# A change to a kernel

A Trainium2 kernel in raw Bass. Each change is traced through the code before it is run; then its result is given, and at the end why.

## The inputs

From the reference program:

~~~python
D_MODEL = 1024
BATCH = 1
SEQ = 128
DEPTH = 2
DEC_BATCH = 1
DEC_SEQ = 128
PAST_LEN = 128
GRID_W = 64
N_EVEN = (DEPTH + 1) // 2
N_ODD = DEPTH // 2
HEAD_DIM = 64
NAT_HEADS = 8
NAT_WIN_H = 8
NAT_WIN_W = 16
DIFF_HEADS = 4
NAT_WIDTH = NAT_HEADS * HEAD_DIM
DIFF_WIDTH = DIFF_HEADS * 2 * HEAD_DIM
EVEN_IN = 3 * NAT_WIDTH + 3 * DIFF_WIDTH
EVEN_OUT = NAT_WIDTH + DIFF_WIDTH
ROPE_THETA = 10000.0
Q_BLOCK = 128
DN_HEADS = 8
DN_DK = 128
DN_DV = 128
DN_QK_WIDTH = DN_HEADS * DN_DK
DN_WIDTH = DN_HEADS * DN_DV
DN_CONV_CH = 2 * DN_QK_WIDTH + DN_WIDTH
DN_CONV = 3
DN_CHUNK = 64
ODD_IN = DN_CONV_CH + 4 * DN_HEADS + DN_WIDTH
N_EXPERTS = 16
N_GROUPS = 4
EXPERTS_PER_GROUP = N_EXPERTS // N_GROUPS
TOP_K = 2
EXPERT_FF = 512
ALPHA = (2 * DEPTH) ** 0.25
BETA = (8 * DEPTH) ** -0.25
EPS = 1e-5
kernel_name = 'nat_diffattn_deltanet_moe_diffusion_step'
F32 = jnp.float32
~~~

The reference program's inputs, by name, type and shape:

~~~text
x_prompt: float32 [1, 128, 1024]
x_sample: float32 [1, 128, 1024]
cache_nat_k: float32 [1, 1, 128, 8, 64]
cache_nat_v: float32 [1, 1, 128, 8, 64]
cache_diff_k: float32 [1, 1, 128, 4, 2, 64]
cache_diff_v: float32 [1, 1, 128, 4, 128]
state_delta: float32 [1, 1, 2, 8, 128, 128]
c: float32 [1, 1024]
c_ctx: float32 [1024]
w_in_even: float32 [1, 1024, 3072]
w_out_even: float32 [1, 1024, 1024]
nat_bias: float32 [1, 8, 15, 31]
diff_lam: float32 [1, 4, 64]
diff_subln: float32 [1, 128]
w_in_odd: float32 [1, 1024, 4128]
conv_odd: float32 [1, 3, 3072]
a_log_odd: float32 [1, 2, 8]
dt_bias_odd: float32 [1, 2, 8]
onorm_odd: float32 [1, 128]
w_out_odd: float32 [1, 1024, 1024]
ada_w: float32 [2, 1024, 6144]
ada_b: float32 [2, 6144]
ln_g: float32 [2, 2, 1024]
ln_b: float32 [2, 2, 1024]
router_w: float32 [1024, 16]
router_b: float32 [16]
moe_wg: float32 [2, 16, 1024, 512]
moe_wu: float32 [2, 16, 1024, 512]
moe_wd: float32 [2, 16, 512, 1024]
~~~

## The kernel

This version passes the check below. Parts that the changes do not touch are left out, as marked.

~~~python
from contextlib import ExitStack
import math
import concourse.bass as bass
from concourse import mybir
P = 128
D = 1024
KC = D // P
T = 256
SLOT = 4096
RING = 6
DEPTH = 2
N_EXP = 16
# ... lines 13 to 19 stand in the diff
FIXED = (14, 15)
UNITS = ((0,), (1,), (8, 9), (2,), (5,), (10, 11), (3,), (6,), (12, 13), (4,), (7,), (14, 15))
SEQ = [(r, m) for unit in UNITS for m in range(3) for r in unit]
# ... lines 23 to 25 left out
LEAN = [b for unit in UNITS for b in ([tuple((r, 0) for r in unit)] if len(unit) == 2 else
# ... lines 27 to 54 left out
def build_program(nc, slots, x_t, consts, even_consts, params, nat_kc, nat_vc, diff_kc, diff_vc, nat_bias, lam_in, state0,
                  y_out, nk_out, nv_out, dk_out, dv_out, st_out):
    ctx = ExitStack()
    with ctx:
        def sb(name, shape):
            return ctx.enter_context(nc.sbuf_tensor(name, shape, F32))
        ring = sb("ring", [P, RING, SLOT])
        res = sb("res", [P, KC, T])
        act_t = sb("act_t", [P, KC, T])
# ... lines 64 to 67 left out
        arena = sb("arena", [P, 17408])
        flags = ctx.enter_context(nc.sbuf_tensor("flags", [P, 3, N_EXP], mybir.dt.int32))
        rstd = sb("rstd", [P, T])[:, :]
        bank = [ctx.enter_context(nc.psum_tensor(f"bank{i}", [P, 512], F32)) for i in range(8)]
        def c_(name):
            a, b = CONST_W[name]
            return cst[:, a:b]
# ... lines 75 to 77 left out
        def p_(name):
            a, b = PARAM_W[name]
            return par[:, a:b]
        ident = c_("ident")
        sems = {}
        def S(name):
            if name not in sems:
                sems[name] = ctx.enter_context(nc.semaphore(name))
            return sems[name]
        slot_full = [S(f"slot_full{k}") for k in range(RING)]
        slot_free = [S(f"slot_free{k}") for k in range(RING)]
# ... lines 89 to 115 left out
        sp_x, sp_a, sp_b, g_tok, beta, nbeta, egc, kdec = (take(32) for _ in range(8))
        negA = take(16)
# ... lines 118 to 123 left out
        def ar(n, reset=False):
            if reset:
                a_at[0] = 0
            a_at[0] += n
            assert a_at[0] <= 17408, a_at[0]
            return arena[:, a_at[0] - n:a_at[0]]
# ... lines 130 to 135 left out
        bias = ar(1024).rearrange("p (h n) -> p h n", h=8)
# ... lines 137 to 162 left out
        dqkv = ar(6144, True).rearrange("p (s n) -> p s n", s=2)
        dgate = ar(2048).rearrange("p (s n) -> p s n", s=2)
        qk_t = ar(4096).rearrange("p (w s h n) -> p w s h n", w=2, s=2, h=HEADS)
        work_at = a_at[0]
        zpad = ar(3 * 260).rearrange("p (b s n) -> p b s n", b=3, s=2)
        conv_o = ar(3 * 256).rearrange("p (b s n) -> p b s n", b=3, s=2)
# ... lines 169 to 185 stand in the diff
        class Chain:
            def __init__(self, eng, name):
                self.eng, self.sem, self.n = eng, S(name), 0
            def link(self, ins):
                ins.then_inc(self.sem, 1)
                self.n += 1
                self.eng.wait_ge(self.sem, self.n)
# ... lines 193 to 195 left out
        def log_exp_table(act):
            act.add_instruction(mybir.InstLoadActFuncSet(name=nc.get_next_instruction_name(), act_func_set_id=6))
# ... lines 198 to 202 left out
        def at_ring(n0, off=0):
            return (n0 + off) % RING, (n0 + off) // RING
        def wait_slot(eng, n0, off=0, turns=None):
            k, t = at_ring(n0, off)
            if turns is None:
                eng.wait_ge(slot_full[k], 16 * (t + 1))
            else:
                eng.wait_ge(slot_full[k], turns * 16 + 16 * (t + 1))
            return k
        def ada_rows(pe, job, bk, stored=None):
            k, t = at_ring(ADA_SLOTS[job])
            pe.wait_ge(slot_full[k], 16 * (t + 1))
            if job >= 1:
                pe.wait_ge(S("ada_stored"), job if stored is None else stored)
# ... lines 217 to 222 left out
        def ada_copy(act, job, bk):
            act.wait_ge(S("ada_rows"), job + 1)
            act.activation(ada_rowbuf[:, job % 2, :], bk[:, :], ACT.Copy).then_inc(S("ada_copied"), 1)
            act.sem_inc(slot_free[at_ring(ADA_SLOTS[job])[0]], 1)
        def ada_columns(pe, job, bk):
            pe.wait_ge(S("ada_copied"), job + 1)
            for m in range(4):
                last = pe.matmul(bk[:, 2 * m:2 * m + 2], ada_rowbuf[:, job % 2, m * P:(m + 1) * P], p_("fold")[:, 0:2],
                                 start=True, stop=True)
            last.then_inc(S("ada_sums"), 1)
        def ada_store(dve, job, bk):
            dve.wait_ge(S("ada_sums"), job + 1)
            sl = slice(8 * job, 8 * job + 8)
            dve.tensor_tensor(mod[:, sl], bk[:, 0:8], p_("ada_b")[:, sl], ALU.add).then_inc(S("ada_stored"), 1)
        def fold_norm(dve, ch, site, l, j):
            sl = slice(site * 16, site * 16 + 16)
            shift, scale = (mod_v[:, l, j + i].rearrange("p c s -> p (c s)") for i in range(2))
# ... lines 240 to 264 left out
        def ln_act(act, ch, site):
# ... lines 266 to 278 left out
            if site < 3:
                act.wait_ge(S("ln_norm"), 2 * site + 2)
                for c in range(4, KC):
                    for s in range(2):
                        i = site * 16 + 2 * c + s
                        last = act.activation(act_t[:, c, s * P:(s + 1) * P], res[:, c, s * P:(s + 1) * P], ACT.Identity,
                                              scale=mod_g[:, i:i + 1], bias=mod_b[:, i:i + 1])
# ... lines 286 to 336 left out
        def transposes(pe, bk, srcs):
            for j, src in enumerate(srcs):
                last = pe.transpose(bk[:, j * P:(j + 1) * P], src, ident)
            return last
        def moe_pe(pe, layer, n0):
# ... lines 342 to 398 left out
            def down(parts):
# ... lines 400 to 404 left out
                for f in range(FC):
                    col = (f % 2) * P + (f // 2) * 64
# ... lines 407 to 515 left out
        def moe_dve(dve, ch, layer, n0):
# ... lines 517 to 639 left out
            def picks(plan, n):
                wide = 64 // len(plan[n])
                for s in range(2):
                    for e, (r, at) in enumerate(plan[n]):
                        col = 16 * s + r
# ... lines 645 to 649 left out
            def experts(plan):
# ... lines 651 to 661 left out
                if plan is LEAN:
                    dve.wait_ge(S("sel_ready"), 6 * L + 4)
                    dve.sem_inc(S("sel_ready"), 2)
                    dve.sem_inc(S("full_step"), 2)
            either(dve, L, ("he_ready", "gates_moved", "pick_ready"), experts)
            for b in range(4):
                if b < 2:
                    dve.wait_ge(S("moe_out"), b + 1 + 2 * L)
                dve.wait_ge(S("res_scaled"), 2 * KC * L + 2 * b + 2)
# ... lines 671 to 678 left out
        def moe_pool(pool, ch, layer):
            L = layer
            pool.wait_ge(S("flags_ready"), L + 1)
            def experts(plan):
                for n, parts in enumerate(plan):
                    if n == 0 or (n == 1 and plan is LEAN):
                        pool.sem_inc(S("xe_ready"), 1)
# ... lines 686 to 689 left out
                    for e, (r, j) in enumerate(parts):
                        at = pool.value_load(flags[0:1, 1, r:r + 1], min_val=0, max_val=2 * T + (2 * 64 if plan is LEAN else 0))
# ... lines 692 to 696 left out
        def out_pe(pe, layer, n0):
            for q in range(2):
                k = wait_slot(pe, n0, q)
# ... lines 700 to 707 left out
        def out_dve(dve, ch, layer, n0):
            for q in range(2):
                for b in range(2):
                    dve.wait_ge(S("mix_done"), 4 * layer + 2 * q + b + 1)
                    if layer == 1:
                        dve.wait_ge(S("res_scaled"), KC + 4 * q + 2 * b + 2)
# ... lines 714 to 718 left out
                                                            gate_col(layer, 2, c, s), r, ALU.mult, ALU.add)
                    last.then_inc(S("res_ready"), 1)
# ... lines 721 to 726 stand in the diff
            return ap.rearrange("p (h n) -> p h n", h=4)
        def mask4(ap):
            return ap.unsqueeze(1).to_broadcast([P, 4, P])
        def level_mask(name, lv):
            at = lv - 1 if name == "half" else lv
            return mask4(c_(name)[:, at * P:(at + 1) * P])
        def per_head(x, s, d, u):
            i = (s * 2 + d) * 8 + 4 * u
            return bcast(x[:, i:i + 4], P)
        def delta_pe(pe):
            def tr(i):
                pe.wait_ge(S("conv_done"), i + 1)
                if i >= 2:
                    pe.wait_ge(S("tok_copied"), i - 1)
                for s in range(2):
                    last = pe.transpose(bank[4 + i % 2][:, s * P:(s + 1) * P], conv_o[:, i % 3, s, :], ident)
                last.then_inc(S("tok_done"), 1)
            for i in range(24):
                k = wait_slot(pe, OIN0, 2 * (i // 4))
                if i >= 3:
                    pe.wait_ge(S("z_copied"), i - 2)
                w = ring[:, k, :].rearrange("p (c n) -> p c n", c=KC)
                for c in range(KC):
# ... lines 750 to 756 stand in the diff
                                             p_("w_ab")[:, c * 32:c * 32 + 32], start=(c == 0), stop=(c == KC - 1))
                    last.then_inc(S("ab_done"), 1)
                if i >= 2:
                    tr(i - 2)
                if i % 4 == 3:
# ... lines 762 to 824 stand in the diff
                        pe.wait_ge(S("xm_ready"), lev(s, lv, u))
                        for j in range(4):
                            last = pe.matmul(bank[4 * u][:, j * P:(j + 1) * P], w["LM"][:, j, :], decay[s][:, u, 0, j, :],
                                             start=True, stop=True)
                        last.then_inc(S("ly_done"), 1)
                    for u in range(2):
# ... lines 831 to 836 stand in the diff
                                pe.matmul(bank[4 * u + 2][:, j * P:(j + 1) * P], xtm, w["Y"][:, j, :], start=True, stop=True)
# ... lines 838 to 843 stand in the diff
                        pe.wait_ge(S("x_summed"), lev(s, LEVELS - 1, u))
                        for w_, bk in ((1, 0), (0, 2)):
# ... lines 846 to 894 left out
        def delta_act(act, ch):
            ab = ab_raw.rearrange("p (s n) -> p s n", s=2)
            for i in range(24):
# ... lines 898 to 902 left out
                act.activation(zpad[:, i % 3, :, 1:129], bank[i % 3][:, 0:T].rearrange("p (s n) -> p s n", s=2),
                               ACT.Copy).then_inc(S("z_copied"), 1)
                if i % 4 == 3:
                    act.sem_inc(slot_free[at_ring(OIN0, 2 * (i // 4))[0]], 1)
                if i % 4 == 0 and i >= 4:
                    ada_copy(act, ADA_MOE0 + i // 4 - 1, bank[6])
                if i >= 1:
                    act.wait_ge(S("conv_sum"), i)
                    act.activation(conv_o[:, (i - 1) % 3], conv_o[:, (i - 1) % 3], ACT.Silu).then_inc(S("conv_done"), 1)
                if 4 <= i < 20:
                    act.wait_ge(S("tok_copied"), i - 3)
                    for s in range(2):
                        h = s * 16 + i - 4
                        act.activation(square[:, s, :], dqkv[:, s, (i - 4) * P:(i - 3) * P], ACT.Square,
                                       accum_out=qk_ss[:, h:h + 1]).then_inc(S("qk_squares"), 1)
# ... lines 918 to 950 stand in the diff
            ev, kv = (x.rearrange("p (s d h) -> p s d h", s=2, d=2) for x in (egc, kdec))
            for i, (dst, d) in enumerate(((ev, 0), (ev, 1), (kv, 0), (kv, 1))):
                last = act.activation(dst[:, :, d, :], gs[:, i], ACT.Exp)
            last.then_inc(S("gsum_copied"), 1)
            def out_rms(s):
                act.wait_ge(S("o_ss"), s + 1)
# ... lines 957 to 975 stand in the diff
                        act.wait_ge(S("st_done"), u + 1)
# ... lines 977 to 982 stand in the diff
                    act.wait_ge(S("dot_done"), 2 * s + q + 1)
                    act.activation(act_t[:, 4 * q:4 * q + 4, s * P:(s + 1) * P],
                                   bank[2 * s + q][:, :].rearrange("p (h n) -> p h n", h=4), ACT.Copy,
                                   scale=p_("onorm")).then_inc(S("dot_copied"), 1)
            act.wait_ge(S("dot_copied"), 4)
            act.sem_inc(S("dot_banks_free"), 1)
        def delta_pool(pool, ch):
            pool.memset(zpad, 0.0).then_inc(S("pad_zero"), 1)
            def masked_forward(s, u):
                pool.tensor_tensor(sets[u]["LM"], mask4(c_(DIRS[0][0])), per_head(g_tok, s, 0, u), ALU.mult)\
                    .then_inc(S("gm_forward"), 1)
            pool.wait_ge(S("g_ready"), 1)
            for u in range(2):
                masked_forward(0, u)
            for s in range(2):
                for u in range(2):
                    pool.wait_ge(S("dt_ready"), 4 * s + 2 * u + 1)
                    pool.tensor_tensor(decay[s][:, u, 0], decay[s][:, u, 0], mask4(c_(DIRS[0][0])), ALU.mult)\
                        .then_inc(S("dtm_ready"), 1)
                for u in range(2):
                    w = sets[u]
                    pool.wait_ge(S("lt_masked"), 2 * s + u + 1)
                    pool.tensor_tensor(w["XT"], w["XT"], mask4(ident), ALU.add).then_inc(S("xt0_ready"), 1)
                for lv in range(1, LEVELS):
                    for u in range(2):
                        w = sets[u]
                        if lv >= 2:
                            pool.wait_ge(S("ly_done"), lev(s, lv - 1, u))
                        pool.tensor_tensor(w["LM"], w["LT"], level_mask("level", lv), ALU.mult).then_inc(S("lm_ready"), 1)
                    for u in range(2):
                        w = sets[u]
                        if lv == 1:
                            pool.wait_ge(S("xt0_ready"), 2 * s + u + 1)
                            pool.wait_ge(S("at_ready"), 2 * s + u + 1)
                        else:
                            pool.wait_ge(S("x_summed"), lev(s, lv - 1, u))
                        pool.tensor_tensor(decay[s][:, u, 1], w["XT"], level_mask("half", lv), ALU.mult)\
# ... lines 1020 to 1022 left out
                    pool.tensor_tensor(decay[s][:, u, 1], sets[u]["XT"], mask4(c_(DIRS[1][0])), ALU.mult)\
                        .then_inc(S("xt_backward"), 1)
                if s == 0:
                    pool.wait_ge(S("vn_done"), 2)
                    pool.dma_start(s0, state0).then_inc(S("s0_in"), 16)
                    for u in range(2):
                        w = sets[u]
                        pool.wait_ge(S("vn_ready"), u + 1)
                        ch.link(pool.tensor_tensor(w["LM"], w["X"], per_head(kdec, s, 0, u), ALU.mult))
                        pool.tensor_tensor(w["LT"], w["Y"], per_head(kdec, s, 1, u), ALU.mult).then_inc(S("kd_ready"), 1)
# ... lines 1033 to 1042 left out
        def delta_dve(dve, ch):
            ab = ab_raw.rearrange("p (s n) -> p s n", s=2)
            cw = p_("conv").rearrange("p (i j) -> p i j", j=3)
            def to_tok(i):
                dve.wait_ge(S("tok_done"), i + 1)
# ... lines 1048 to 1058 stand in the diff
                    dve.wait_ge(S("tok_done"), i - 2)
                z, y = zpad[:, i % 3], conv_o[:, i % 3]
# ... lines 1061 to 1063 left out
                if i >= 3:
                    to_tok(i - 3)
                if i % 4 == 2 and i >= 6:
                    ada_store(dve, ADA_MOE0 + i // 4 - 1, bank[6])
# ... lines 1068 to 1102 stand in the diff
                ss, oo = o_ss[:, s * 8:s * 8 + 8], o_d[:, s, :].rearrange("p (h n) -> p h n", h=8)
                if step == 0:
                    ch.link(dve.tensor_tensor(o_square, o_d[:, s, :], o_d[:, s, :], ALU.mult))
                elif step == 1:
# ... lines 1107 to 1123 stand in the diff
                    if s == 1:
                        dve.wait_ge(S(f"state_out{2 + u}"), 16)
                    dve.wait_ge(S("kk_done"), i + 1)
                    dve.wait_ge(S("dt_ready"), 2 * i + 2)
                    ch.link(dve.tensor_tensor(decay[s][:, u, 1], decay[s][:, u, 1], mask4(c_(DIRS[1][0])), ALU.mult))
                    dve.wait_ge(S("dtm_ready"), i + 1)
                    ch.post(dve.tensor_tensor(w["X"], decay[s][:, u, 0], per_head(nbeta, s, 0, u), ALU.mult))
                    ch.link(dve.tensor_tensor(w["XT"], decay[s][:, u, 1], per_head(nbeta, s, 1, u), ALU.mult))
                    ch.link(dve.tensor_tensor(w["X"], w["X"], w["XT"], ALU.add))
                    ch.link(dve.tensor_tensor(w["LT"], w["X"], ps(4 * u + 2), ALU.mult))
                    dve.tensor_tensor(w["XT"], w["LT"], level_mask("level", 0), ALU.mult).then_inc(S("lt_masked"), 1)
                for u in range(2):
                    w = sets[u]
                    ch.link(dve.tensor_tensor(w["AT"][:, 0], decay[s][:, u, 0], ps(4 * u + 3), ALU.mult))
                    dve.tensor_tensor(w["AT"][:, 1], decay[s][:, u, 1], ps(4 * u + 3), ALU.mult).then_inc(S("at_ready"), 1)
                for u in range(2):
                    dve.wait_ge(S("x0_copied"), 2 * s + u + 1)
                    dve.tensor_tensor(decay[s][:, u, 0], sets[u]["X"], level_mask("half", 1), ALU.mult)\
                        .then_inc(S("xm_ready"), 1)
                for lv in range(1, LEVELS):
                    for u in range(2):
                        w = sets[u]
                        dve.wait_ge(S("dx_done"), lev(s, lv, u))
                        if lv < LEVELS - 1:
                            ch.link(dve.tensor_tensor(w["X"], w["X"], ps(4 * u + 2), ALU.add))
                            dve.tensor_tensor(decay[s][:, u, 0], w["X"], level_mask("half", lv + 1), ALU.mult)\
                                .then_inc(S("xm_ready"), 1)
                        dve.tensor_tensor(w["XT"], w["XT"], ps(4 * u + 1), ALU.add).then_inc(S("x_summed"), 1)
# ... lines 1152 to 1158 left out
                    dve.tensor_tensor(decay[s][:, u, 0], sets[u]["XT"], mask4(c_(DIRS[0][0])), ALU.mult)\
                        .then_inc(S("xt_forward"), 1)
                if s == 1:
                    for u in range(2):
# ... lines 1163 to 1165 left out
                        ch.post(dve.tensor_tensor(w["LM"], ps(4 * u), per_head(egc, s, 0, u), ALU.mult))
                        ch.link(dve.tensor_tensor(w["LT"], ps(4 * u + 1), per_head(egc, s, 1, u), ALU.mult))
                        ch.link(dve.tensor_tensor(w["LM"], v, w["LM"], ALU.subtract))
                        dve.tensor_tensor(w["LT"], v, w["LT"], ALU.subtract).then_inc(S("rhs_ready"), 1)
                    for u in range(2):
                        w = sets[u]
                        oo = heads4(o_d[:, s, 512 * u:512 * u + 512])
                        dve.wait_ge(S("ks_done"), 2 * u + 2)
# ... lines 1174 to 1179 stand in the diff
                    ch.link(dve.tensor_tensor(w["X"], ps(4 * u), per_head(beta, s, 0, u), ALU.mult))
                    dve.tensor_tensor(w["Y"], ps(4 * u + 1), per_head(beta, s, 1, u), ALU.mult).then_inc(S("vn_ready"), 1)
# ... lines 1182 to 1190 left out
            dve.wait_ge(S("ada_stored"), ADA_ODD)
# ... lines 1192 to 1197 left out
        def _(pe):
# ... lines 1199 to 1205 left out
            for n in range(12):
                q, s = n // 2, n % 2
                k = wait_slot(pe, EIN0, 2 * q)
# ... lines 1209 to 1222 left out
            for n in range(8):
                wi, s = n // 2, n % 2
                col = (0, 512, 1536, 2048)[wi]
# ... lines 1226 to 1233 left out
            pe.wait_ge(S("ada_stored"), ADA_PROJ)
            def sc(p):
# ... lines 1236 to 1238 left out
                for j in range(2):
                    bk = bank[p % 2 + 6 * j]
# ... lines 1241 to 1320 left out
        def _(act):
# ... lines 1322 to 1375 left out
            for p in range(19):
                if p < 16:
# ... lines 1378 to 1381 left out
                    for j in range(2):
                        act.wait_ge(S("max_done"), 2 * p + j + 1)
                        act.activation(probs[:, p % 2, j, 0:nk], bank[p % 2 + 6 * j][:, 0:nk], ACT.Exp,
                                       bias=mx[:, 2 * p + j:2 * p + j + 1],
# ... lines 1386 to 1419 left out
        def _(dve):
# ... lines 1421 to 1441 left out
            for q in range(6):
# ... lines 1443 to 1463 left out
                dve.sem_inc(S("proj_copied"), 1)
                dve.sem_inc(slot_free[at_ring(EIN0, 2 * q)[0]], 1)
# ... lines 1466 to 1508 left out
            dve.sem_inc(S("o_normed"), 1)
            dve.wait_ge(S("ada_stored"), ADA_EVEN)
# ... lines 1511 to 1524 left out
        def _(sp):
            sp.dma_start(par[:, :], params).then_inc(S("params_in"), 16)
            sp.dma_start(ident, consts[:, 0:P]).then_inc(S("ident_in"), 16)
            for k in range(RING):
                sp.dma_start(ring[:, k, :], slots[k]).then_inc(slot_full[k], 16)
                if k == ADA_FIRST - 1:
# ... lines 1531 to 1538 stand in the diff
                    if pos == n0 + 3 * len(FIXED):
                        sp.wait_ge(S("turns_ready"), layer + 1)
                    if r < len(FIXED):
# ... lines 1542 to 1548 stand in the diff
        def _(pool):
            ch = Chain(pool, "pool_step")
            pool.dma_start(act_t[:, :, :], x_t).then_inc(S("x_in"), 16)
            pool.wait_ge(slot_full[0], 16)
# ... lines 1553 to 1558 left out
            pool.tensor_tensor(bias, bias, ec_("window").unsqueeze(1).to_broadcast([P, 8, P]), ALU.add).then_inc(S("bias_ready"), 1)
# ... lines 1560 to 1574 left out
def shape_constants():
# ... lines 1576 to 1584 left out
    ar = (i // 64).astype(f)[:, None] * inv
# ... lines 1586 to 1598 left out
def kernel(**inputs):
# ... lines 1600 to 1618 left out
    order = {}
    for at, block in ((MOE0, moe_slots(0)), (MOE1, moe_slots(1)), (EOUT0, rows(a["w_out_even"][0], 512)),
                      (OOUT0, rows(a["w_out_odd"][0], 512))):
        order.update({at + i: w for i, w in enumerate(block)})
    for at, block in ((EIN0, rows(a["w_in_even"][0], 512)),
# ... lines 1624 to 1630 stand in the diff
        return np.broadcast_to(v.reshape(1, -1), (P, v.size))
    par = {
        "cond": np.pad(feat(np.stack([a["c_ctx"], a["c"][0]])).transpose(0, 2, 1), ((0, 0), (0, 0), (0, 30))).reshape(P, -1),
# ... lines 1634 to 1671 left out
~~~

## The check

Each version is built for the chip and then run in the instruction-level simulator with its race detector on. The run must end, and the outputs must be finite and agree with the reference within bounds. A version can fail by a data race, a semaphore race, a deadlock, NaN or inf, wrong values, a read of memory that it has not written, or a refusal by the build. The simulator fills memory that was never written with NaN and refuses most reads of bytes that still belong to an earlier tile.

## Change 1, to the kernel above

~~~diff
--- before.py
+++ after.py
@@ -13,7 +13,7 @@
 FF = 512
 FC = FF // P
 HEADS = 8
-EIN0, EOUT0, MOE0, OIN0, OOUT0, MOE1, N_SLOTS = 4, 19, 24, 72, 86, 90, 138
+EIN0, EOUT0, MOE0, OIN0, SCRATCH, OOUT0, MOE1, N_SLOTS = 4, 19, 24, 72, 86, 87, 91, 139
 ADA_SLOTS = (list(range(4)) + [EIN0 + 2 * q + 1 for q in range(6)] + [EIN0 + 12 + q for q in range(3)]
              + [EOUT0 + 2 + q for q in range(3)] + [OIN0 + 2 * q + 1 for q in range(6)] + [OOUT0 + 2, OOUT0 + 3])
 ADA_FIRST, ADA_PROJ, ADA_EVEN, ADA_MOE0, ADA_ODD, N_ADA = 4, 10, 13, 16, 22, 24
@@ -169,17 +169,18 @@
         square = ar(256).rearrange("p (s n) -> p s n", s=2)
         a_at[0] = work_at
         sets = [{}, {}]
-        for n in ("X", "XT", "LT", "LM", "Y"):
+        for names in (("X", "XT", "LT"), ("LM", "Y")):
             for w in sets:
-                w[n] = ar(512).rearrange("p (h n) -> p h n", h=4)
+                for n in names:
+                    w[n] = ar(512).rearrange("p (h n) -> p h n", h=4)
         for w, f in zip(sets, (dqkv[:, 0, 0:1024], dqkv[:, 1, 0:1024])):
             w["AT"] = f.rearrange("p (d h n) -> p d h n", d=2, h=4)
         st_stage = dqkv[:, 1, 1024:2048].rearrange("p (b h n) -> p b h n", b=2, h=4)
         st_buf = [[st_stage[:, 0], st_stage[:, 1]], [sets[0]["XT"], sets[1]["XT"]]]
         o_square = dqkv[:, 1, 1024:2048]
-        act_flat = act_t[:, :, :].rearrange("p c n -> p (c n)")
-        s0 = act_flat.rearrange("p (d h n) -> p d h n", d=2, h=HEADS)
-        decay = [f.rearrange("p (u d h n) -> p u d h n", u=2, d=2, h=4) for f in (act_flat, dqkv[:, 0, 1024:3072])]
+        scratch = ring[:, SCRATCH % RING, :]
+        s0 = scratch[:, 2048:4096].rearrange("p (d h n) -> p d h n", d=2, h=HEADS)
+        decay = [f.rearrange("p (u d h n) -> p u d h n", u=2, d=2, h=4) for f in (scratch[:, 0:2048], dqkv[:, 0, 1024:3072])]
         def bcast(ap, n):
             return ap.unsqueeze(2).to_broadcast([ap.shape[0], ap.shape[1], n])
         block = ctx.enter_context(nc.Block())
@@ -721,6 +722,7 @@
                 dve.sem_inc(slot_free[at_ring(n0, q)[0]], 1)
             dve.wait_ge(S("res_ready"), 8 * layer + 4)
         DIRS = (("le", "gt"), ("ge", "lt"))
+        QK_ORDER = [(w, s, hq) for s in range(2) for hq in range(2) for w in range(2)]
         def lev(s, lv, u):
             return s * 2 * (LEVELS - 1) + 2 * (lv - 1) + u + 1
         def heads4(ap):
@@ -750,7 +752,7 @@
                     last = pe.matmul(bank[i % 3][:, 0:T], w[:, c, (i % 4) * P:(i % 4 + 1) * P], act_t[:, c, :],
                                      start=(c == 0), stop=(c == KC - 1))
                 last.then_inc(S("z_done"), 1)
-                if i == 20:
+                if i == 0:
                     for s in range(2):
                         for c in range(KC):
                             last = pe.matmul(bank[3][:, s * 32:s * 32 + 32], act_t[:, c, s * P:(s + 1) * P],
@@ -762,63 +764,77 @@
                     ada_rows(pe, ADA_MOE0 + i // 4, bank[6])
                 if i % 4 == 1 and i >= 5:
                     ada_columns(pe, ADA_MOE0 + i // 4 - 1, bank[6])
-            pe.wait_ge(S("z_copied"), 24)
-            for q in range(2):
+            def gate_part(job, bk, c0, c1):
+                q, s = job % 2, job // 2
                 k = wait_slot(pe, OIN0, 12 + q)
                 w = ring[:, k, :].rearrange("p (c n) -> p c n", c=KC)
-                for s in range(2):
-                    if (q, s) == (0, 1):
-                        tr(22)
-                        tr(23)
-                    if q == 1 and s == 1:
-                        pe.wait_ge(S("ab_copied"), 1)
-                    for c in range(KC):
-                        last = pe.matmul(bank[2 * q + s][:, :], act_t[:, c, s * P:(s + 1) * P], w[:, c, :],
-                                         start=(c == 0), stop=(c == KC - 1))
+                for c in range(c0, c1):
+                    last = pe.matmul(bk[:, :], act_t[:, c, s * P:(s + 1) * P], w[:, c, :], start=(c == 0), stop=(c == KC - 1))
+                if c1 == KC:
                     last.then_inc(S("dg_done"), 1)
-                    if q == 0 and s == 1:
-                        pe.wait_ge(S("g_ready"), 1)
-                        gv = g_tok.rearrange("p (s d h) -> p s d h", s=2, d=2)
-                        for i, (m, d) in enumerate((("le", 0), ("ge", 1), ("gt", 0), ("lt", 1))):
-                            last = pe.matmul(bank[7][:, i * 16:i * 16 + 16], c_(m), gv[:, :, d, :], start=True, stop=True)
-                        last.then_inc(S("gsum_done"), 1)
-                    for n in ((), range(0, 3), range(3, 6), range(6, 8))[2 * q + s]:
-                        w_, s_, hq = n // 4, (n // 2) % 2, n % 2
-                        pe.wait_ge(S("qk_ready"), n + 1)
-                        if n < 2:
-                            pe.wait_ge(S("tok_copied"), 23 + n)
-                        else:
-                            pe.wait_ge(S("qkt_copied"), n - 1)
-                        col = w_ * 1024 + 4 * hq * P
-                        transposes(pe, bank[4 + n % 2], [dqkv[:, s_, col + j * P:col + (j + 1) * P] for j in range(4)])\
-                            .then_inc(S("qkt_done"), 1)
-                if q == 0:
-                    ada_columns(pe, ADA_ODD - 1, bank[6])
-            pe.wait_ge(S("qkt_copied"), 8)
+            def qk_turn(n, bk):
+                w_, s_, hq = QK_ORDER[n]
+                pe.wait_ge(S("qk_ready"), n + 1)
+                col = w_ * 1024 + 4 * hq * P
+                transposes(pe, bk, [dqkv[:, s_, col + j * P:col + (j + 1) * P] for j in range(4)]).then_inc(S("qkt_done"), 1)
+            def differences(s, u):
+                for d, name in enumerate(("LM", "Y")):
+                    pe.wait_ge(S(("gm_forward", "gm_backward")[d]), 2 * s + u + 1)
+                    pe.matmul(bank[4 * u + d][:, :], c_(DIRS[d][1]), sets[u][name].rearrange("p h n -> p (h n)"),
+                              start=True, stop=True).then_inc(S("diff_done"), 1)
+            def key_products(s, u):
+                for j in range(4):
+                    kt = qk_t[:, 1, s, 4 * u + j, :]
+                    pe.matmul(bank[4 * u + 2][:, j * P:(j + 1) * P], kt, kt, start=True, stop=True)
+                    last = pe.matmul(bank[4 * u + 3][:, j * P:(j + 1) * P], kt, qk_t[:, 0, s, 4 * u + j, :],
+                                     start=True, stop=True)
+                last.then_inc(S("kk_done"), 1)
+            tr(22)
+            ada_columns(pe, ADA_ODD - 1, bank[6])
+            pe.wait_ge(S("g_ready"), 1)
+            gv = g_tok.rearrange("p (s d h) -> p s d h", s=2, d=2)
+            for i, (m, d) in enumerate((("le", 0), ("ge", 1), ("gt", 0), ("lt", 1))):
+                last = pe.matmul(bank[7][:, i * 16:i * 16 + 16], c_(m), gv[:, :, d, :], start=True, stop=True)
+            last.then_inc(S("gsum_done"), 1)
+            pe.wait_ge(S("z_copied"), 24)
+            differences(0, 0)
+            tr(23)
+            for n in range(4):
+                pe.wait_ge(S("tok_copied"), 23 + n % 2)
+                if n >= 2:
+                    pe.wait_ge(S("qkt_copied"), n - 1)
+                qk_turn(n, bank[4 + n % 2])
+            pe.wait_ge(S("qkt_copied"), 2)
+            pe.wait_ge(S("ab_copied"), 1)
+            key_products(0, 0)
+            pe.wait_ge(S("qkt_copied"), 4)
+            differences(0, 1)
+            pe.wait_ge(S("ada_stored"), ADA_ODD)
             pe.wait_ge(S("gsum_copied"), 1)
-            pe.wait_ge(S("dg_copied"), 4)
-            pe.wait_ge(S("ada_stored"), ADA_ODD)
+            key_products(0, 1)
+            for n in range(4, 8):
+                if n < 6:
+                    pe.wait_ge(S("dt_ready"), 2 * (n - 4) + 2)
+                else:
+                    pe.wait_ge(S("qkt_copied"), n - 1)
+                qk_turn(n, bank[1 + 4 * (n % 2)])
+            pe.wait_ge(S("qkt_copied"), 7)
             for s in range(2):
-                for u in range(2):
-                    i = 2 * s + u
-                    w = sets[u]
-                    if s == 1:
+                if s == 1:
+                    for u in range(2):
                         pe.wait_ge(S("st_ready"), 2 * u + 2)
                         pe.wait_ge(S("gm_backward"), 3 + u)
-                    for d, name in enumerate(("LM", "Y")):
-                        pe.wait_ge(S(("gm_forward", "gm_backward")[d]), i + 1)
-                        pe.matmul(bank[4 * u + d][:, :], c_(DIRS[d][1]), w[name].rearrange("p h n -> p (h n)"),
-                                  start=True, stop=True).then_inc(S("diff_done"), 1)
-                    for j in range(4):
-                        kt = qk_t[:, 1, s, 4 * u + j, :]
-                        pe.matmul(bank[4 * u + 2][:, j * P:(j + 1) * P], kt, kt, start=True, stop=True)
-                        last = pe.matmul(bank[4 * u + 3][:, j * P:(j + 1) * P], kt, qk_t[:, 0, s, 4 * u + j, :],
-                                         start=True, stop=True)
-                    last.then_inc(S("kk_done"), 1)
+                        differences(1, u)
+                        key_products(1, u)
+                    pe.wait_ge(S("dt_ready"), 6)
                 for u in range(2):
+                    gate_part(2 * s, bank[1], 4 * u, 4 * u + 4)
                     pe.wait_ge(S("xt0_ready"), 2 * s + u + 1)
                     transposes(pe, bank[4 * u], [sets[u]["XT"][:, j, :] for j in range(4)]).then_inc(S("x0_done"), 1)
                 for lv in range(1, LEVELS):
+                    if 2 <= lv <= 5:
+                        pe.wait_ge(S("at_ready"), 2 * s + 1)
+                        gate_part(2 * s + 1, bank[3], 2 * lv - 4, 2 * lv - 2)
                     for u in range(2):
                         w = sets[u]
                         pe.wait_ge(S("lm_ready"), lev(s, lv, u))
@@ -831,6 +847,10 @@
                         w = sets[u]
                         pe.wait_ge(S("ly_copied"), lev(s, lv, u))
                         pe.wait_ge(S("xtm_ready"), lev(s, lv, u))
+                        if lv == 1 and u == 0:
+                            pe.wait_ge(S("dg_copied"), 2 * s + 1)
+                        if lv == 1 and u == 1:
+                            pe.wait_ge(S("qkt_copied"), 8)
                         for j in range(4):
                             xtm = decay[s][:, u, 1, j, :]
                             if lv < LEVELS - 1:
@@ -838,6 +858,7 @@
                             last = pe.matmul(bank[4 * u + 1][:, j * P:(j + 1) * P], w["Y"][:, j, :], xtm,
                                              start=True, stop=True)
                         last.then_inc(S("dx_done"), 1)
+                pe.wait_ge(S("dg_copied"), 2 * s + 2)
                 if s == 1:
                     pe.wait_ge(S("s0_in"), 16)
                     for u in range(2):
@@ -918,33 +939,37 @@
                         act.wait_ge(S("qk_squares"), 2 * (i - 4) + s + 1)
                 if i == 21:
                     log_exp_table(act)
+                    act.wait_ge(S("sp_abs"), 1)
+                    ch.link(act.activation(sp_b, sp_b, ACT.Exp, scale=-1.0))
+                    act.activation(sp_b, sp_b, ACT.Ln, bias=1.0).then_inc(S("sp_ln"), 1)
+                    act.activation(beta.rearrange("p (s n) -> p s n", s=2), ab[:, :, 16:32], ACT.Exp, scale=-1.0)\
+                       .then_inc(S("beta_exp"), 1)
+                    act.activation(negA, p_("a_log"), ACT.Exp).then_inc(S("a_exp"), 1)
                     act.wait_ge(S("qk_ss"), 1)
                     ch.link(act.activation(qk_ss, qk_ss, ACT.Ln))
                     act.activation(qk_ss, qk_ss, ACT.Exp, scale=-0.5).then_inc(S("qk_rs"), 1)
             ada_copy(act, ADA_ODD - 1, bank[6])
             act.wait_ge(S("conv_sum"), 24)
             act.activation(conv_o[:, 23 % 3], conv_o[:, 23 % 3], ACT.Silu).then_inc(S("conv_done"), 1)
-            log_exp_table(act)
-            act.wait_ge(S("sp_abs"), 1)
-            ch.link(act.activation(sp_b, sp_b, ACT.Exp, scale=-1.0))
-            act.activation(sp_b, sp_b, ACT.Ln, bias=1.0).then_inc(S("sp_ln"), 1)
-            act.activation(beta.rearrange("p (s n) -> p s n", s=2), ab[:, :, 16:32], ACT.Exp, scale=-1.0)\
-               .then_inc(S("beta_exp"), 1)
-            act.activation(negA, p_("a_log"), ACT.Exp).then_inc(S("a_exp"), 1)
             def qkt_copy(n):
-                w, s, hq = n // 4, (n // 2) % 2, n % 2
+                w, s, hq = QK_ORDER[n]
+                bk = bank[4 + n % 2] if n < 4 else bank[1 + 4 * (n % 2)]
                 act.wait_ge(S("qkt_done"), n + 1)
-                act.activation(qk_t[:, w, s, 4 * hq:4 * hq + 4, :], heads4(bank[4 + n % 2][:, :]), ACT.Copy)\
+                act.activation(qk_t[:, w, s, 4 * hq:4 * hq + 4, :], heads4(bk[:, :]), ACT.Copy)\
                    .then_inc(S("qkt_copied"), 1)
-            for q in range(2):
-                for s in range(2):
-                    act.wait_ge(S("dg_done"), 2 * q + s + 1)
-                    act.activation(dgate[:, s, q * 512:(q + 1) * 512], bank[2 * q + s][:, :], ACT.Silu)\
-                       .then_inc(S("dg_copied"), 1)
-                    if s == 1:
-                        act.sem_inc(slot_free[at_ring(OIN0, 12 + q)[0]], 1)
-                    for n in ((), range(0, 3), range(3, 6), range(6, 8))[2 * q + s]:
-                        qkt_copy(n)
+            def gate_copy(job):
+                q, s = job % 2, job // 2
+                act.wait_ge(S("dg_done"), job + 1)
+                act.activation(dgate[:, s, q * 512:(q + 1) * 512], bank[1 + 2 * q][:, :], ACT.Copy).then_inc(S("dg_copied"), 1)
+                if s == 1:
+                    act.sem_inc(slot_free[at_ring(OIN0, 12 + q)[0]], 1)
+            def gate_silu(s):
+                act.wait_ge(S("dg_copied"), 2 * s + 2)
+                act.activation(dgate[:, s, :], dgate[:, s, :], ACT.Silu).then_inc(S("dg_silu"), 1)
+            def decays(s, u):
+                for d in range(2):
+                    act.wait_ge(S("diff_done"), 4 * s + 2 * u + d + 1)
+                    act.activation(decay[s][:, u, d], heads4(bank[4 * u + d][:, :]), ACT.Exp).then_inc(S("dt_ready"), 1)
             log_exp_table(act)
             act.wait_ge(S("gsum_done"), 1)
             gs = bank[7][:, 0:64].rearrange("p (i s h) -> p i s h", i=4, s=2)
@@ -957,19 +982,30 @@
                 ss = o_ss[:, s * 8:s * 8 + 8]
                 ch.link(act.activation(ss, ss, ACT.Ln))
                 act.activation(ss, ss, ACT.Exp, scale=-0.5).then_inc(S("o_rs"), 1)
+            wait_slot(act, SCRATCH)
+            decays(0, 0)
+            for n in range(4):
+                qkt_copy(n)
+            decays(0, 1)
+            for n in range(4, 8):
+                qkt_copy(n)
             for s in range(2):
-                for u in range(2):
-                    for d in range(2):
-                        act.wait_ge(S("diff_done"), 4 * s + 2 * u + d + 1)
-                        act.activation(decay[s][:, u, d], heads4(bank[4 * u + d][:, :]), ACT.Exp).then_inc(S("dt_ready"), 1)
+                if s == 1:
+                    for u in range(2):
+                        decays(1, u)
+                    gate_silu(0)
                 for u in range(2):
                     act.wait_ge(S("x0_done"), 2 * s + u + 1)
                     act.activation(sets[u]["X"], heads4(bank[4 * u][:, :]), ACT.Copy).then_inc(S("x0_copied"), 1)
+                gate_copy(2 * s)
                 for lv in range(1, LEVELS):
                     for u in range(2):
                         act.wait_ge(S("ly_done"), lev(s, lv, u))
                         act.activation(sets[u]["Y"], heads4(bank[4 * u][:, :]), ACT.Copy).then_inc(S("ly_copied"), 1)
+                    if lv == 5:
+                        gate_copy(2 * s + 1)
                     if s == 1 and lv == 4:
+                        log_exp_table(act)
                         out_rms(0)
                 if s == 0:
                     for u in range(2):
@@ -977,6 +1013,8 @@
                         for d in range(2):
                             act.activation(st_buf[u][d], heads4(bank[4 * u + 3 * d][:, :]), ACT.Copy)\
                                .then_inc(S("st_ready"), 1)
+            gate_silu(1)
+            log_exp_table(act)
             out_rms(1)
             for s in range(2):
                 for q in range(2):
@@ -1048,11 +1086,14 @@
                 dve.tensor_copy(dqkv[:, :, i * P:(i + 1) * P], bank[4 + i % 2][:, 0:T].rearrange("p (s n) -> p s n", s=2))\
                    .then_inc(S("tok_copied"), 1)
             def qk_norm(n):
-                w, s, hq = n // 4, (n // 2) % 2, n % 2
+                w, s, hq = QK_ORDER[n]
                 at = w * 1024 + 4 * hq * P
                 h = s * 16 + w * 8 + 4 * hq
                 qk = heads4(dqkv[:, s, at:at + 512])
                 dve.tensor_tensor(qk, qk, bcast(qk_ss[:, h:h + 4], P), ALU.mult).then_inc(S("qk_ready"), 1)
+            def qk_norms(ns):
+                for n in ns:
+                    qk_norm(n)
             for i in range(24):
                 dve.wait_ge(S("z_copied"), i + 1)
                 if i >= 3:
@@ -1068,35 +1109,42 @@
                 if i == 20:
                     dve.wait_ge(S("qk_squares"), 32)
                     dve.tensor_scalar(qk_ss, qk_ss, 1e-6, None, ALU.add).then_inc(S("qk_ss"), 1)
+                if i == 1:
+                    dve.wait_ge(S("ab_done"), 1)
+                    dve.tensor_copy(ab, bank[3][:, 0:64].rearrange("p (s n) -> p s n", s=2)).then_inc(S("ab_copied"), 1)
+                    dve.wait_ge(S("ab_copied"), 1)
+                    xv = sp_x.rearrange("p (s n) -> p s n", s=2)
+                    ch.link(dve.tensor_tensor(xv, ab[:, :, 0:16], p_("dt_bias").unsqueeze(1).to_broadcast([P, 2, 16]), ALU.add))
+                    ch.link(dve.tensor_scalar(sp_a, sp_x, -1.0, None, ALU.mult))
+                    dve.tensor_tensor(sp_b, sp_a, sp_x, ALU.max).then_inc(S("sp_abs"), 1)
                 if i == 22:
+                    dve.wait_ge(S("sp_ln"), 1)
+                    ch.link(dve.scalar_tensor_tensor(sp_a, sp_x, 0.0, sp_b, ALU.max, ALU.add))
+                    ch.link(dve.tensor_scalar(sp_a, sp_a, -1.0, None, ALU.mult))
+                    dve.wait_ge(S("a_exp"), 1)
+                    dve.tensor_tensor(g_tok.rearrange("p (s n) -> p s n", s=2), sp_a.rearrange("p (s n) -> p s n", s=2),
+                                      negA.unsqueeze(1).to_broadcast([P, 2, 16]), ALU.mult).then_inc(S("g_ready"), 1)
                     dve.wait_ge(S("qk_rs"), 1)
                     rv = qk_ss.rearrange("p (s w h) -> p s w h", s=2, w=2)
                     ch.link(dve.tensor_scalar(rv[:, :, 0, :], rv[:, :, 0, :], float(P) ** -0.5, None, ALU.mult))
                 if i >= 22:
-                    qk_norm(2 * (i - 22))
-                    qk_norm(2 * (i - 22) + 1)
-            for i in range(21, 24):
-                to_tok(i)
-            dve.wait_ge(S("ab_done"), 1)
-            dve.tensor_copy(ab, bank[3][:, 0:64].rearrange("p (s n) -> p s n", s=2)).then_inc(S("ab_copied"), 1)
-            dve.wait_ge(S("ab_copied"), 1)
-            xv = sp_x.rearrange("p (s n) -> p s n", s=2)
-            ch.link(dve.tensor_tensor(xv, ab[:, :, 0:16], p_("dt_bias").unsqueeze(1).to_broadcast([P, 2, 16]), ALU.add))
-            ch.link(dve.tensor_scalar(sp_a, sp_x, -1.0, None, ALU.mult))
-            dve.tensor_tensor(sp_b, sp_a, sp_x, ALU.max).then_inc(S("sp_abs"), 1)
-            dve.wait_ge(S("sp_ln"), 1)
-            ch.link(dve.scalar_tensor_tensor(sp_a, sp_x, 0.0, sp_b, ALU.max, ALU.add))
-            dve.wait_ge(S("a_exp"), 1)
+                    qk_norms(range(2 * (i - 22), 2 * (i - 22) + 2))
+            def masked_backward(s, u):
+                dve.tensor_tensor(sets[u]["Y"], mask4(c_(DIRS[1][0])), per_head(g_tok, s, 1, u), ALU.mult)\
+                    .then_inc(S("gm_backward"), 1)
+            dve.wait_ge(S("g_ready"), 1)
+            to_tok(21)
+            for u in range(2):
+                masked_backward(0, u)
+            qk_norms((4, 5))
+            to_tok(22)
+            ada_store(dve, ADA_ODD - 1, bank[6])
+            to_tok(23)
+            qk_norms((6, 7))
             dve.wait_ge(S("beta_exp"), 1)
-            ch.link(dve.tensor_scalar(sp_a, sp_a, -1.0, None, ALU.mult))
-            dve.tensor_tensor(g_tok.rearrange("p (s n) -> p s n", s=2), sp_a.rearrange("p (s n) -> p s n", s=2),
-                              negA.unsqueeze(1).to_broadcast([P, 2, 16]), ALU.mult).then_inc(S("g_ready"), 1)
             ch.link(dve.tensor_scalar(beta, beta, 1.0, None, ALU.add))
             ch.link(dve.reciprocal(beta, beta))
             ch.link(dve.tensor_scalar(nbeta, beta, -1.0, None, ALU.mult))
-            for n in range(4, 8):
-                qk_norm(n)
-            ada_store(dve, ADA_ODD - 1, bank[6])
             def ps(i):
                 return heads4(bank[i][:, :])
             def gated_norm(s, step):
@@ -1107,17 +1155,12 @@
                     ch.link(dve.tensor_reduce(ss, o_square.rearrange("p (h n) -> p h n", h=8), AX, ALU.add))
                     dve.tensor_scalar(ss, ss, 1.0 / P, EPS, ALU.mult, ALU.add).then_inc(S("o_ss"), 1)
                 elif step == 2:
+                    dve.wait_ge(S("dg_silu"), s + 1)
                     ch.link(dve.tensor_tensor(o_d[:, s, :], o_d[:, s, :], dgate[:, s, :], ALU.mult))
                 else:
                     dve.wait_ge(S("o_rs"), s + 1)
                     dve.tensor_tensor(oo, oo, bcast(ss, P), ALU.mult).then_inc(S("do_ready"), 1)
-            def masked_backward(s, u):
-                dve.tensor_tensor(sets[u]["Y"], mask4(c_(DIRS[1][0])), per_head(g_tok, s, 1, u), ALU.mult)\
-                    .then_inc(S("gm_backward"), 1)
             for s in range(2):
-                for u in range(2):
-                    if s == 0:
-                        masked_backward(s, u)
                 for u in range(2):
                     i = 2 * s + u
                     w = sets[u]
@@ -1174,6 +1217,7 @@
                         ch.post(dve.tensor_tensor(oo, ps(4 * u + 2), per_head(egc, s, 0, u), ALU.mult))
                         ch.link(dve.tensor_tensor(w["Y"], ps(4 * u + 3), per_head(egc, s, 1, u), ALU.mult))
                         ch.link(dve.tensor_tensor(oo, oo, w["Y"], ALU.add))
+                    dve.sem_inc(slot_free[SCRATCH % RING], 1)
                 for u in range(2):
                     w = sets[u]
                     dve.wait_ge(S("vn_done"), 2 * s + u + 1)
@@ -1531,8 +1575,12 @@
                     sp.dma_start(cst[:, P:N_CONST], consts[:, P:N_CONST]).then_inc(S("consts_in"), 16)
             for pos in range(RING, N_SLOTS):
                 k = pos % RING
+                if pos == SCRATCH:
+                    sp.wait_ge(slot_free[k], pos // RING)
+                    sp.sem_inc(slot_full[k], 16)
+                    continue
                 layer = 0 if MOE0 <= pos < MOE0 + 3 * N_EXP else 1 if pos >= MOE1 else None
-                row = pos
+                row = pos - (pos > SCRATCH)
                 if layer is not None:
                     n0 = (MOE0, MOE1)[layer]
                     r, m = SEQ[pos - n0]
@@ -1542,7 +1590,7 @@
                         at = 3 * FIXED[r]
                     else:
                         at = sp.value_load(flags[0:1, 0, r:r + 1], min_val=0, max_val=3 * N_EXP - 3)
-                    row = at + (n0 + m)
+                    row = at + (n0 + m - (n0 > SCRATCH))
                 sp.wait_ge(slot_free[k], pos // RING)
                 sp.dma_start(ring[:, k, :], slots[bass.ds(row, 1)].rearrange("a p n -> (a p) n")).then_inc(slot_full[k], 16)
         @block.gpsimd
@@ -1624,7 +1672,7 @@
                       (OIN0, rows(np.concatenate([w_odd[:, :3072], w_odd[:, 3104:]], 1), 512))):
         order.update({at + i + min(i, 6): w for i, w in enumerate(block)})
     order.update(dict(zip(ADA_SLOTS, ada)))
-    slots = np.stack([order[i] for i in range(N_SLOTS)])
+    slots = np.stack([order[i] for i in range(N_SLOTS) if i != SCRATCH])
     x = np.stack([a["x_prompt"][0], a["x_sample"][0]])
     x_t = np.ascontiguousarray(x.reshape(2, P, KC, P).transpose(3, 2, 0, 1).reshape(P, KC, T))
     def rep(v):
~~~

### Trace

1. Hunks in order.
 - Constants: SCRATCH=86 is added; OOUT0 becomes 87, MOE1 91, N_SLOTS 139.
 - Arena: `sets` are laid out again; `s0` and `decay[0]` move from `act_t` to ring slot 86 % 6 = 2.
 - QK_ORDER replaces the w-major order.
 - PE: `ab` moves from i=20 to i=0 (bank 3). The tail becomes `gate_part` (banks 1, 3), `qk_turn` (banks 4, 5, then 1, 5), `differences`, `key_products`.
 - Act: softplus moves to i=21; `qkt_copy` follows QK_ORDER and takes new banks; new `gate_copy`, `gate_silu`, `decays`.
 - DVE: `ab` at i=1, `g_tok` at i=22, the tail is reordered, a `dg_silu` wait and one `slot_free` increment are added.
 - SP: skips the load at 86, and rows above it drop by 1. Host: `slots` omits SCRATCH.

2. Ring counts. Slot 2 holds positions 2, 8, ..., 80, which is 14 DMAs, so `slot_full[2]` is 224. SP at 86 runs `sp.wait_ge(slot_free[k], 14)` and adds 16, giving 240. `wait_slot(act, SCRATCH)` waits for 16*(14+1) = 240. Position 80 = OIN0+8 is released by act at i=19. Could SP be stuck before 86? Position 84 needs 78 (released at i=15), and 85 needs 79 (`ada` job 19, copied at i=16). Neither needs the tail, so the grant arrives.

3. Release. Position 92 uses slot 2 and waits for `slot_free[2]` at 15. `dve.sem_inc(slot_free[SCRATCH % RING], 1)` sits in the s == 1 branch, after `dve.wait_ge(S("ks_done"), 2 * u + 2)` reached 4. The printed waits place this after both units' initial-state products; their PE lines are left out. `s0` takes columns 2048:4096 and `decay[0]` 0:2048, so they are disjoint.

4. Rows. Position 87 reads row 86. In MOE1, `row = at + (n0 + m - 1)` reaches 45+91+2-1 = 137, the last of 138 rows. `order` holds 72..85, 87, 88, the `ada` slots 89, 90, and 91..138. Complete. MoE lines that are left out may use the new alignment 91 % 6 = 1; the printed `at_ring` handles any base.

5. Arena. From `work_at`: zpad 780, conv_o 768, square 256, ending at 1804. X0, XT0, LT0 take 0:1536; X1, XT1, LT1 1536:3072; LM and Y 3072:5120. Early masked writes to LM and Y therefore miss conv_o. X writes come after `kk_done`, which PE issues after tr(23), the last conv_o read. The total is 12288+5120 = 17408, equal to the limit.

6. Softplus. DVE at i=1 waits for `ab_done`, which PE gives at i=0. Act at i=21 waits for `sp_abs`; DVE at i=22 waits for `sp_ln` and `a_exp` before `g_ready`. No cycle. Silu after the Ln table at i=21 needs another table; the old code had the same sequence, and the Trainium skill's activation page says the back end places a load before each activation that needs one. That closes on the build, not on the removed line.

7. Tail order on PE: tr(22), `ada_columns(21)`, gsum, `differences(0,0)` on banks 0, 1 after `z_copied` 24, tr(23) on bank 5 after `tok_copied` 22. Turns 0..3 use banks 4, 5 with `tok_copied` 23/24 or `qkt_copied` n-1. `key_products(0,0)` uses banks 2, 3 after `ab_copied`; `differences(0,1)` uses 4, 5 after `qkt_copied` 4; `key_products(0,1)` uses 6, 7 after `ada_stored` 22 and `gsum_copied`. DVE stores `ada` job 21 between to_tok(22) and to_tok(23), which PE does not block. No deadlock here.

8. Turns 4..7 use banks 1, 5, 1, 5. Turn 4 waits for `dt_ready` 2, turn 5 for 4, turn 6 for `qkt_copied` 5, turn 7 for 6. Act runs decays(0,1) and then copies 4..7. PSUM reuse is covered.

9. The SBUF sources of those turns need the same test. QK_ORDER[4] = (0,1,0) reads `dqkv[:, 1, 0:512]`, and QK_ORDER[6] = (0,1,1) reads `dqkv[:, 1, 512:1024]`. Set 1 has `w["AT"]` over `dqkv[:, 1, 0:1024]`. DVE writes it at s=0, u=1: `w["AT"][:, 0]` onto turn 4's source, `w["AT"][:, 1]` onto turn 6's. Does anything make DVE wait for those transposes?

10. DVE's waits before that write, from the printed lines at s=0: `kk_done` 1 then 2, `dt_ready` 2 then 4, `dtm_ready` 1 then 2, and its own chain. PE raises `kk_done` 2 at the end of `key_products(0, 1)`, before the loop `for n in range(4, 8)`. Act raises `dt_ready` 4 in `decays(0, 1)`, before `qkt_copy(4)`. Pool's `dtm_ready` 2 follows `dt_ready` 3. `x0_copied`, which would follow all turns, is waited for only after the AT writes. No `qkt_done` or `qkt_copied` wait is printed on DVE, and the stretch from `kk_done` to AT has no left-out line. In the old PE code all eight turns and `pe.wait_ge(S("qkt_copied"), 8)` stood ahead of every `kk_done`; that placing carried the order and is gone for turns 4 to 7.

11. Could time hide it? Turn 4 can issue right behind `kk_done` 2, and DVE has several 512-column operations before AT of set 1, so values may come out right. Turn 6 waits on act's copy of turn 4, so it trails further. Still, nothing orders PE's read with DVE's write. The Trainium skill's overview says engines run in parallel and synchronise only through semaphores. AT of set 0 covers q of s=0, turns 0 and 2, which precede `kk_done` 1, so that half holds.

12. Remaining places. Gate job 0 on bank 1 follows `qkt_copied` 7; job 1 on bank 3 follows `at_ready` 1; lv 1 waits for `dg_copied` 1 before bank 1 and `qkt_copied` 8 before bank 5. At s=1, `dt_ready` 6 frees bank 1 and `at_ready` 3 frees bank 3 for the gate jobs. `dg_silu` precedes step 2. `act_t` is rewritten after act has waited for every `dg_done`. These hold.

13. Ranking: the unordered pair on `dqkv[:, 1, 0:1024]` (PE transposes of turns 4 and 6 against DVE's AT of set 1) is a property of the wait graph on every schedule. No deadlock or refusal was found ahead of it. The forecast is a data race reported in SBUF; a pass would need the detector to go by observed timing only.

Verdict before the run: it fails with a data race (chance of passing: 10 in 100).

### Result

The version failed with a data race.

~~~text
RaceCondition: Single-core race (core 0)
WRITE(arena) without proper synchronization with prior op READ(arena) which is PE instruction #1625, but this WRITE is only synchronized with PE instructions through #1624.
Prior Instruction I-3807 :  PE Matmult wait:S[qk_ready]>=5 out=[dt.float32@bank1_set:[[512, 128], [1, 128]]] in=[dt.float32@cst_set:[[2617, 128], [1, 128]], dt.float32@arena_set+3072:[[17408, 128], [1, 128]]] start_tensor_calc=True stop_tensor_calc=True is_transpose=True tile_size=(128, 128) tile_position=(0, 0) 
Current Instruction I-9979 : DVE TensorTensor out=[dt.float32@arena_set+3072:[[17408, 128], [1, 512]]] in=[dt.float32@ring_set+9216:[[24576, 128], [1, 512]], dt.float32@bank7_set:[[512, 128], [1, 512]]] op=AluOpType.mult  update:S[dve_step]++1
~~~

## Trying a fix

Steps 9 and 10 found this fault. PE #1625 reads arena+3072, turn 4's `dqkv[:, 1, 0:512]`; DVE I-9979 writes `w["AT"][:, 0]` of set 1 there from bank7, synchronised only through PE #1624. DVE needs `qkt_done` 7, which also covers turn 6 under `w["AT"][:, 1]`.

~~~diff
--- before.py
+++ after.py
@@ -1178,4 +1178,5 @@
                 for u in range(2):
                     w = sets[u]
+                    dve.wait_ge(S("qkt_done"), 4 * u + 3)
                     ch.link(dve.tensor_tensor(w["AT"][:, 0], decay[s][:, u, 0], ps(4 * u + 3), ALU.mult))
                     dve.tensor_tensor(w["AT"][:, 1], decay[s][:, u, 1], ps(4 * u + 3), ALU.mult).then_inc(S("at_ready"), 1)
~~~

The wait is for 3 on set 0 and 7 on set 1, so turns 0, 2, 4 and 6 end before either AT half is written. PE reaches turn 6 through `qk_ready`, `dt_ready` and `qkt_copied`, none of which needs AT, so no cycle arises. Only PE raises `qkt_done`, so its eighth increment follows the counted ones. The remaining risk is a further race in the rearranged tail or the scratch slot's release, partly in left-out lines; a pass is likelier. Chance of passing: 80 in 100.

The patched version passed the check.

The pass confirms that no reported fault lay behind this one in the simulator; the patched version was not run on a chip. The patch cures the fault. On set 1, `w["AT"][:, 0]` needs only turn 4, count 5, yet it also waits for turn 6, which is more order than that half needs. For set 0 and at s=1 the wait adds no order, since `kk_done` already follows those turns.

## Why change 1 failed

The rule that decides the case is that a semaphore wait orders only work that comes before the counted increment, and that an overwrite by another engine must be ordered after the end of the read, directly or through a chain of waits. It rests on the message and on the Trainium skill's overview, by which engines synchronise only through semaphores. Before the change, the wait for all eight copies stood ahead of every `kk_done` and protected the same AT lines.

Chip harm is unclear: several DVE operations precede the write, so timing may hide it, but nothing guarantees that (not run).

The trace in hindsight. The forecast before the change was run was right, and steps 9 and 10 decided it. The message shows the turn 4 pair; the turn 6 pair with `w["AT"][:, 1]` follows from the code and was not itself reported. Step 3's order for the initial-state products and step 4's remark on MoE alignment rest partly on left-out lines. Step 11's doubt is settled as regards the checker: it reports a missing order even where the timing may hide it.

To carry over. When work is moved past a semaphore signal, list every engine that used that signal as proof the work was done, and check each aliased buffer it then overwrites; here `dqkv[:, 1, 0:1024]` was both a transpose source and set 1's `AT`.
